# A change to a kernel

A Trainium2 kernel in raw Bass. Each change is traced through the code before it is run; then its result is given, and at the end why.

## The inputs

From the reference program:

~~~python
D_MODEL = 2048
BATCH = 1
SEQ = 256
DEPTH = 1
DEC_BATCH = 8
DEC_SEQ = 8
PAST_LEN = 2048
PAGE_SIZE = 128
HG_HEADS = 8
HG_DK = 128
HG_DV = 128
HG_WIDTH = HG_HEADS * HG_DV
HG_CHUNK = 64
DA_HEADS = 8
DA_DH = 64
DA_DV = 2 * DA_DH
DA_WIDTH = DA_HEADS * DA_DV
N_BUCKETS = 32
REL_MAX_DISTANCE = 128
Q_BLOCK = 128
D_FF = ((8 * D_MODEL // 3 + 255) // 256) * 256
RMS_EPS = 1e-6
NEG_INF = -1e30
_IN_SIZES = (HG_HEADS * HG_DK, HG_HEADS * HG_DK, HG_WIDTH, HG_WIDTH,
             2 * DA_HEADS * DA_DH, 2 * DA_HEADS * DA_DH, DA_WIDTH, D_MODEL, D_MODEL)
IN_SPLIT_POINTS = tuple(int(s) for s in np.cumsum(_IN_SIZES)[:-1])
N_IN = int(sum(_IN_SIZES))
kernel_name = 'hgrn2_diffattn_gated_hybrid_step'
_drawn_inputs = setup_inputs
def setup_inputs(seed: int = 0) -> dict:
    key = jax.random.key(seed)
    ks = jax.random.split(key, 26)
    n_pages = PAST_LEN // PAGE_SIZE
    n_used = DEC_BATCH * n_pages
    n_pool = n_used + max(1, n_used // 4)
    f32 = jnp.float32
    def nrm(k, shape, scale):
        return jax.random.normal(k, shape, f32) * scale
    def gain(k, shape):
        return 1.0 + 0.02 * jax.random.normal(k, shape, f32)
    page_table = jax.random.permutation(ks[5], n_pool)[:n_used].reshape(DEC_BATCH, n_pages).astype(jnp.int32)
    return {
        'x_prompt': nrm(ks[0], (BATCH, SEQ, D_MODEL), 1.0),
        'x_sample': nrm(ks[1], (DEC_BATCH, DEC_SEQ, D_MODEL), 1.0),
        'cache_k': nrm(ks[2], (DEPTH, n_pool, PAGE_SIZE, 2 * DA_HEADS, DA_DH), 1.0),
        'cache_v': nrm(ks[3], (DEPTH, n_pool, PAGE_SIZE, DA_HEADS, DA_DV), 1.0),
        'state_hgrn': nrm(ks[4], (DEPTH, DEC_BATCH, HG_HEADS, HG_DK, HG_DV), 0.5),
        'page_table': page_table,
        'norm_mix_pre': gain(ks[6], (DEPTH, D_MODEL)),
        'norm_mix_post': gain(ks[7], (DEPTH, D_MODEL)),
        'norm_ffn_pre': gain(ks[8], (DEPTH, D_MODEL)),
        'norm_ffn_post': gain(ks[9], (DEPTH, D_MODEL)),
        'w_in': nrm(ks[10], (DEPTH, D_MODEL, N_IN), D_MODEL ** -0.5),
        'hg_lb_logits': nrm(ks[11], (DEPTH + 1, HG_HEADS * HG_DK), 0.1),
        'hg_norm_w': gain(ks[12], (DEPTH, HG_DV)),
        'da_lambda_q1': nrm(ks[13], (DEPTH, DA_DH), 0.1),
        'da_lambda_k1': nrm(ks[14], (DEPTH, DA_DH), 0.1),
        'da_lambda_q2': nrm(ks[15], (DEPTH, DA_DH), 0.1),
        'da_lambda_k2': nrm(ks[16], (DEPTH, DA_DH), 0.1),
        'da_subln_w': gain(ks[17], (DEPTH, DA_DV)),
        'rel_bias_table': nrm(ks[18], (N_BUCKETS, 2 * DA_HEADS), 0.5),
        'w_branch_hg': nrm(ks[19], (DEPTH, HG_WIDTH, D_MODEL), HG_WIDTH ** -0.5),
        'w_branch_da': nrm(ks[20], (DEPTH, DA_WIDTH, D_MODEL), DA_WIDTH ** -0.5),
        'w_out': nrm(ks[21], (DEPTH, D_MODEL, D_MODEL), D_MODEL ** -0.5),
        'w_ffn_up': nrm(ks[22], (DEPTH, D_MODEL, 2 * D_FF), D_MODEL ** -0.5),
        'w_ffn_down': nrm(ks[23], (DEPTH, D_FF, D_MODEL), D_FF ** -0.5),
    }
def setup_inputs(seed=0):
    import zlib
    import numpy as np
    out = dict(_drawn_inputs(seed))
    spreads = {}
    factors = {'norm_mix_post': 3.429,
     'norm_ffn_pre': 3.44,
     'norm_ffn_post': 4.814,
     'hg_norm_w': 6.201,
     'da_subln_w': 4.38}
    for name, (base, spread) in spreads.items():
        noise = np.random.default_rng([zlib.crc32(name.encode()), seed]).standard_normal(out[name].shape)
        drawn = base * np.exp(spread * noise) if base else spread * noise
        out[name] = jnp.asarray(drawn.astype(out[name].dtype))
    for name, factor in factors.items():
        out[name] = (out[name] * factor).astype(out[name].dtype)
    return out
~~~

## The kernel

This version passes the check below. Parts that the changes do not touch are left out, as marked.

~~~python
from contextlib import ExitStack
import concourse.bass as bass
from concourse import mybir
ALU = mybir.AluOpType
ACT = mybir.ActivationFunctionType
AX_X = mybir.AxisListType.X
F32 = mybir.dt.float32
F32R = mybir.dt.float32r
I32 = mybir.dt.int32
P = 128
D_MODEL, D_FF = 2048, 5632
SEQ, NB, NQ = 256, 8, 8
T = SEQ + NB * NQ
HEADS, MAPS, DH, DV = 8, 16, 64, 128
PAGE, PAGES, POOL = 128, 16, 160
PAST = PAGE * PAGES
CHUNK, CHUNKS = 64, T // 64
# ... lines 18 to 39 left out
        self.use, self.ahead = {}, {}
# ... lines 41 to 66 left out
class Steps:
    def __init__(self, sem, names, lead=0):
        self.sem, self.names, self.lead, self.next = sem, names.split(), lead, 0
    def at(self, rnd, name):
        return len(self.names) * (rnd + self.lead) + self.names.index(name) + 1
    def begin(self):
        self.next = 0
    def done(self, ins, name):
        assert self.names[self.next] == name, (self.names[self.next], name)
        self.next += 1
        ins.then_inc(self.sem, 1)
    def last(self, rnd):
        return self.at(rnd, self.names[-1])
def build(nc, xT, ck, cv, st, pt, w_in, w_hg, w_da, w_out, w_up, w_dn, nrm, hgw, lbl, lamv,
          table, c_ident, c_scan, c_causal, c_own, c_pick, c_hot, c_coef,
          y_T, k_T, v_T, h_p, h_s):
    with ExitStack() as ctx:
        def sb(name, shape, dt=F32, where=None):
            return (where or ctx).enter_context(nc.sbuf_tensor(name, shape, dt))
        def sem(name):
            return ctx.enter_context(nc.semaphore(name))
        uT = nc.dram_tensor("uT", (N_U, P, T), F32, kind="Internal").ap()
        bias_rows = nc.dram_tensor("bias_rows", (MAPS, P, BIAS_L), F32, kind="Internal").ap()
        v_rows = nc.dram_tensor("v_rows", (NB * NQ, HEADS, DV), F32, kind="Internal").ap()
        w_hi = [sb(f"w_hi{j}", [P, 1024], F32R) for j in range(HALVES)]
        w_lo = [sb(f"w_lo{j}", [P, 1024], F32R) for j in range(HALVES)]
        ident = sb("ident", [P, P])
# ... lines 94 to 104 left out
        o_hg, o_da = o_all[:, 0:HEADS, :], o_all[:, HEADS:, :]
        stage = [sb(f"stage{j}", [P, 4, T]) for j in range(2)]
        ps = ctx.enter_context(nc.psum_tensor("ps", [P, 8, 512], F32))
# ... lines 108 to 117 left out
        lb_t = sb("lb_t", [P, 8, HEADS], F32, at_in)
# ... lines 119 to 123 left out
        v_all = sb("v_all", [NB * NQ, HEADS * DV], F32, at_x)
# ... lines 125 to 131 left out
        at_r = ExitStack()
        mq, mk, mv = (sb(n, [P, T], F32, at_r) for n in ("mq", "mk", "mv"))
        s0 = sb("s0", [P, NB, DV], F32, at_r)
        mb = sb("mb", [P, 2, 2 * P], F32, at_r)
        q_rows = sb("q_rows", [P, HEADS, 32], F32, at_r)
# ... lines 137 to 143 stand in the diff
        l_all = sb("l_all", [P, 2], F32, at_r)
        w_row = sb("w_row", [P, 1], F32, at_r)
        mx = sb("mx", [P, 4], F32, at_r)
        nmx = sb("nmx", [P, 4], F32, at_r)
        sm = sb("sm", [P, 4], F32, at_r)
        rc = sb("rc", [P, 4], F32, at_r)
        state = sb("state", [P, 2, DV], F32, at_r)
        s_mid = sb("s_mid", [P, DV], F32, at_r)
        q_pad = sb("q_pad", [P, 4, 3 * NQ], F32, at_r)
        i_smp = sb("i_smp", [P, 4, 2, 2 * NQ], F32, at_r)
        kd_smp = sb("kd_smp", [P, 4, 2, 2 * NQ], F32, at_r)
        s_all = sb("s_all", [P, PAST + NQ], F32, at_r)
        n_e = sb("n_e", [P, T], F32, at_r)
# ... lines 157 to 163 left out
        qg_all = sb("qg_all", [P, T + CHUNK], F32, at_h)
        qg = qg_all[:, 0:T]
        v_tok = sb("v_tok", [P, 2, P], F32, at_h)
        i_tok = sb("i_tok", [P, 3, DV], F32, at_h)
        kd_tok = sb("kd_tok", [P, 3, P], F32, at_h)
        i_own = sb("i_own", [P, NB // 2, DV], F32, at_h)
        s_at = sb("s_at", [P, 2, 3 * P], F32, at_h)
        pd2 = sb("pd2", [P, 3 * P], F32, at_h)
        pd = sb("pd", [P, 3 * P], F32, at_h)
        pdt = pd2.rearrange("p (c k) -> p c k", c=3)
        e_neg = pd2[:, 0:T]
# ... lines 175 to 184 stand in the diff
        n_rs, n_rs2 = n_sq[:, 0:T], n_sq[:, T:]
        sq_all = sb("sq_all", [P, T + SEQ], F32, at_mix)
        at_mix.close()
        at_r.close()
        at_in.close()
# ... lines 190 to 196 left out
        s_smp = sb("s_smp", [P, HEADS * NB * NQ], F32, at_branch)
# ... lines 198 to 200 left out
        br_hi = [x_hi[:, 0:HEADS, :], sb("br_hi1", [P, HEADS, T], F32R, at_branch)]
        br_lo = [x_hi[:, HEADS:, :], sb("br_lo1", [P, HEADS, T], F32R, at_branch)]
# ... lines 203 to 230 left out
        u_pe = Steps(sem("u_pe"), "bias ss")
        u_act = Steps(sem("u_act"), "h0 s0 h1 s1 h2 s2 h3 s3 h4 s4 h5 s5 h6 s6 lb_e lam_e h7 s7 root")
        u_vec = Steps(sem("u_vec"), "ones tab l0 l1 a1 l2 a2 l3 a3 l4 a4 l5 a5 lb_max lb_d lam_p lam_d l6 a6 l7 a7 sum bias_vec"
                      " lb_s lb_r lb omlb lam1 lam2 neg cf rs")
        copied = sem("copied")
        bias_stored = sem("bias_stored")
        new_v_turned, new_v_kept, new_v_stored = sem("new_v_turned"), sem("new_v_kept"), sem("new_v_stored")
# ... lines 238 to 244 stand in the diff
        h_pool = Steps(sem("h_pool"), "stored", 1)
        head_stored = sem("head_stored")
        page_used = sem("page_used")
        mix_landed = sem("mix_landed")
        v_n_landed = sem("v_n_landed")
        k_pe = Steps(sem("k_pe"), "new s0 s1 s2 s3", 1)
        k_pool = Steps(sem("k_pool"), "ss", 1)
        k_act = Steps(sem("k_act"), "q silu g0 g1 g2 g3 p sq rt rt_da", 1)
        k_vec = Steps(sem("k_vec"), "new silu m0 m1 m2 near m3 mx nmx r w rs on og rs_da da", 1)
        v_pe = Steps(sem("v_pe"), "pt pn new ot", 1)
        v_act = Steps(sem("v_act"), "p0 pn o ot", 1)
        v_vec = Steps(sem("v_vec"), "p1 o", 1)
        q_zero = sem("q_zero")
        d_pe = Steps(sem("d_pe"), "ss")
        d_act = Steps(sem("d_act"), "h6 hh sq rt dh0 dh1")
        d_vec = Steps(sem("d_vec"), "l6 hl r n dl0 dl1")
        b_act = Steps(sem("b_act"), "e0 e1 e2 e3 hi0 hi1")
        b_vec = Steps(sem("b_vec"), "yh0 yh1 yd0 sum0 lo0 yd1 sum1 lo1")
        gate_landed = [sem(f"gate_landed{b}") for b in range(4)]
        x_back = sem("x_back")
        m_act = Steps(sem("m_act"), "c0 c1 c2 c3 sq")
        m_vec = Steps(sem("m_vec"), "part sum", 1)
        e_pe = Steps(sem("e_pe"), "ss rs")
        l_act = Steps(sem("l_act"), "q0 c0 q1 c1 q2 c2 q3 c3")
        l_vec = Steps(sem("l_vec"), "s0 s1 s2")
        e_act = Steps(sem("e_act"), "rt ha rs h0 h1 sq0 h2 h3 sq1 h4 h5 sq2 h6 h7 sq3 rt2")
        e_vec = Steps(sem("e_vec"), "rs na xa n0 x0 la l0 n1 x1 n2 x2 l1 n3 x3 l2 n4 x4 l3 n5 x5 l4"
                      " t0 n6 x6 l5 n7 x7 l6 t1 l7 t2 t3 sum rs2")
        e_pe2 = Steps(sem("e_pe2"), "ss")
        f_act = Steps(sem("f_act"), "e")
        f_vec = Steps(sem("f_vec"), "g gs u act")
        down_done = sem("down_done")
        g_act = Steps(sem("g_act"), "c0 c1 c2 c3 c4 c5 c6 c7 q0 q1 w")
        g_vec = Steps(sem("g_vec"), "p0 s0 p1 s1")
        t_act = Steps(sem("t_act"), "q0 w0 q1 w1 q2 w2 q3 w3 q4 w4 q5 w5 q6 w6 q7 w7")
        t_vec = Steps(sem("t_vec"), "s0 s1 s2 s3 s4 s5 s6")
        y_pe = Steps(sem("y_pe"), "ss rs p0 p1 p2 p3 p4")
        y_act = Steps(sem("y_act"), "rt y0 y1 y2 y3 y4")
        y_vec = Steps(sem("y_vec"), "rs n0 n1 n2 n3 n4 m5 y5 m6 y6 m7 y7 m8 y8")
# ... lines 284 to 286 left out
        def w_granule(w, q, n):
            return w.rearrange("s q p n -> q s p n")[q][bass.ds(n, 1)].rearrange("a p n -> (a p) n")
# ... lines 289 to 292 left out
        def split_hi(act, r, slot, use, first=False):
# ... lines 294 to 296 left out
            act.activation(w_hi[slot % HALVES][:, :], raw[slot][:, :], ACT.Copy).then_inc(hi_ready, 1)
# ... lines 298 to 302 left out
        def first_hi(act, r, slot, use):
# ... lines 304 to 306 left out
            act.activation(w_hi[slot % HALVES][:, :], raw[slot][:, :], ACT.Copy).then_inc(hi_ready, 1)
# ... lines 308 to 313 left out
        def round_hi(act, r, kind, q):
# ... lines 315 to 317 left out
            act.activation(w_hi[q % HALVES][:, :], raw[ring_of(r).slot[kind, q]][:, :], ACT.Copy).then_inc(hi_ready, 1)
# ... lines 319 to 331 left out
        def products(pe, r, slot, xh, xl, bank, q, nq, free, by_bank=True):
# ... lines 333 to 372 left out
        def in_products(pe, r, q, free, bank=0):
            products(pe, r, q, lambda c: x_hi[:, 2 * q + c, :], lambda c: x_lo[:, 2 * q + c, :], bank, q, 8, free)
        NT = [(0, P), (P, P), (2 * P, CHUNK)]
# ... lines 376 to 391 left out
        def token_roots(act, bank, at):
            act.activation(root[:, 0:2], ps[:, bank:bank + 2, at], ACT.Sqrt, scale=1.0 / D_MODEL, bias=eps_c[:, 0:1])
            return act.activation(root[0:CHUNK, 2:3], ps[0:CHUNK, bank, at + 1:at + 2], ACT.Sqrt, scale=1.0 / D_MODEL,
                                  bias=eps_c[0:CHUNK, 0:1])
        def spread_roots(pe, bank):
            for c, (t0, n) in enumerate(NT):
                ins = pe.matmul(ps[:, bank, t0:t0 + n], root[0:n, c:c + 1].broadcast_to([n, P]), ident[0:n, 0:n],
# ... lines 399 to 402 left out
                pe.matmul(ps[:, 7, 0:P], ones[:, :], ones[:, :], start=True, stop=True)
        def bank_ready(eng, s, m, r_end):
            if m < 3:
                eng.wait_ge(set_done, 3 * s + m + 1)
            else:
                eng.wait_ge(granule_used, r_end)
        CONSTS = 16 * 12
        def head_loads(pool, h):
            pool.wait_ge(h_pe.sem, h_pe.at(h - 1, "vk"))
            pool.wait_ge(h_vec.sem, h_vec.at(h - 1, "nmax"))
            for dst, tile in ((mq, DQT), (mk, DKT), (mv, DVT)):
                pool.dma_start(dst[:, :], uT[bass.ds(tile + h, 1)].rearrange("a p t -> (a p) t")).then_inc(head_landed, 16)
            for m in range(2):
                skew = bass.AP(bias_rows.tensor, (2 * h + m) * (P * BIAS_L) + P - 1,
                               [[BIAS_L - 1, P], [1, 2 * P]])
                pool.dma_start(mb[:, m, :], skew).then_inc(head_landed, 16)
        def state_load(pool, h):
            pool.wait_ge(h_vec.sem, h_vec.at(h, "nmax"))
            pool.dma_start(s0[:, :, :], st.rearrange("b h p v -> h p b v")[
                bass.ds(h, 1)].rearrange("a p b v -> (a p) b v")).then_inc(s0_landed, 16)
        def read_set(dve, s, to, stored, bank=0):
# ... lines 424 to 431 left out
        def act_head(act, q, h):
            x = stage[0]
            if q == 1:
                h_act.begin()
                act.wait_ge(set_out, 4 * hg_set(h) + 2)
                act.wait_ge(h_pool.sem, h_pool.last(h - 1))
                h_act.done(act.activation(kin[:, :], x[:, 1, :], ACT.Sigmoid), "ef")
            if q == 2:
                act.wait_ge(h_pe.sem, h_pe.at(h, "vk"))
                h_act.done(act.activation(v_tok[:, :, :], ps[:, 6, 0:2 * P].rearrange("p (c d) -> p c d", c=2),
                                          ACT.Copy), "tok")
                act.wait_ge(h_vec.sem, h_vec.at(h, "kin"))
                h_act.done(act.activation(lg[:, :], fg[:, :], ACT.Ln), "lg")
            if q == 3:
# ... lines 446 to 448 left out
                h_act.done(act.activation(kd[:, :], lg[:, :], ACT.Exp), "eG")
# ... lines 450 to 455 left out
                h_act.done(ins, "p")
            if q == 4:
                act.wait_ge(h_pe.sem, h_pe.at(h, "i_t"))
                h_act.done(by_token(act, i_tok, 6, 2), "i_tok")
            if q == 5:
                act.wait_ge(h_pe.sem, h_pe.at(h, "kd_t"))
                h_act.done(by_token(act, kd_tok, 4, 3), "kd_tok")
            if q == 6:
                act.wait_ge(h_pe.sem, h_pe.at(h, "o_s0"))
                h_act.done(act.activation(i_tok[:, 2, :], ps[:, 6, 2 * P:3 * P], ACT.Copy), "i_smp")
                act.wait_ge(h_pe.sem, h_pe.at(h, "pd_t"))
                h_act.done(act.activation(pdt[:, :, :], ps[:, 5, 0:3 * P].rearrange("p (c d) -> p c d", c=3),
                                          ACT.Copy), "pdt")
            if q == 7:
                act.wait_ge(h_pe.sem, h_pe.at(h, "pv"))
                h_act.done(act.activation(o_da[:, bass.ds(h, 1), 0:SEQ].rearrange("p a t -> p (a t)"),
                                          ps[:, 6, 0:SEQ], ACT.Copy), "o_att")
        def by_token(act, dst, bank, blocks):
            return act.activation(dst[:, 0:blocks, :], ps[:, bank, 0:blocks * P].rearrange("p (c d) -> p c d", c=blocks),
                                  ACT.Copy)
        kg_smp = kg[:, KG_SMP:].rearrange("p (j s t) -> p j s t", j=4, s=2)
# ... lines 477 to 480 left out
        def vec_head(dve, q, h):
# ... lines 482 to 485 left out
            if q == 1:
                h_vec.begin()
                dve.wait_ge(set_out, 4 * hg_set(h) + 3)
                h_vec.done(dve.tensor_copy(i_smp[:, :, 1, :], by_four(x[:, 2, :])), "i_smp")
                dve.wait_ge(h_act.sem, h_act.at(h, "ef"))
                chain(dve.tensor_scalar(fg[:, :], kin[:, :], omlb[:, bass.ds(h, 1)], lb[:, bass.ds(h, 1)],
                                        ALU.mult, ALU.add), "fg")
                h_vec.done(dve.tensor_scalar(kin[:, :], fg[:, :], -1.0, 1.0, ALU.mult, ALU.add), "kin")
                dve.wait_ge(h_pe.sem, h_pe.at(h, "scores"))
# ... lines 495 to 506 left out
            if q == 2:
                dve.wait_ge(h_act.sem, h_act.at(h, "lg"))
                chain(dve.tensor_tensor_scan(G[:, :], scan_keep[:, :], lg[:, :], 0.0, ALU.mult, ALU.add), "G")
                for t0, k, n in ((0, SEQ // CHUNK, CHUNK), (SEQ, NB, NQ)):
# ... lines 511 to 514 left out
            if q == 3:
                dve.wait_ge(h_act.sem, h_act.at(h, "eG"))
                dve.tensor_tensor(qg[:, :], x[:, 0, :], eG[:, :], ALU.mult)
                four = kg[:, 0:6 * CHUNK].rearrange("p (b s t) -> p b s t", b=2, s=3)[:, :, 0:3:2, :]
                dve.tensor_tensor(four, by_chunks(e_neg), by_chunks(kin), ALU.mult)
                dve.tensor_tensor(kg_smp[:, :, 1, :], by_four(e_neg), by_four(kin), ALU.mult)
                dve.tensor_tensor(kd_smp[:, :, 1, :], by_four(kd), by_four(kin), ALU.mult)
                chain(dve.tensor_tensor(kd[:, 0:SEQ], kd[:, 0:SEQ], kin[:, 0:SEQ], ALU.mult), "qk")
                for c in (0, 2):
                    own_end, next_end = (eG[:, CHUNK * k + CHUNK - 1:CHUNK * k + CHUNK] for k in (c, c + 1))
                    at, pair = KG_AT[c], KG_PAIR[c + 1]
                    dve.tensor_scalar(kg[:, pair:pair + CHUNK], kg[:, at:at + CHUNK], own_end, None, ALU.mult)
                    now = slice(CHUNK * c, CHUNK * c + CHUNK)
                    dve.tensor_scalar(kd[:, now], kd[:, now], next_end, None, ALU.mult)
                dve.tensor_scalar(qg_all[:, T:], qg[:, 3 * CHUNK:SEQ], eG[:, 3 * CHUNK - 1:3 * CHUNK], None, ALU.mult)
                q_smp = qg[:, SEQ:T].rearrange("p (j g t) -> p j g t", g=2, t=NQ)
                q_at = q_pad[:, :, :]
                q_two = bass.AP(q_at.tensor, q_at.offset, [list(q_at.ap[0]), [3 * NQ, 4], [2 * NQ, 2], [1, NQ]])
                h_vec.done(dve.tensor_copy(q_two, q_smp), "qkd")
            if q == 4:
                dve.wait_ge(h_act.sem, h_act.at(h, "p"))
# ... lines 536 to 545 left out
            def new_state(b, bank):
                for k in range(4 * b, 4 * b + 4):
                    last = SEQ + NQ * k + NQ - 1
                    ins = dve.scalar_tensor_tensor(s0[:, k, :], s0[:, k, :], eG[:, last:last + 1],
                                                   ps[:, bank, k % 4 * DV:(k % 4 + 1) * DV], ALU.mult, ALU.add)
                return ins
            if q == 5:
                dve.wait_ge(h_pe.sem, h_pe.at(h, "a"))
                dve.sem_inc(passed, 1)
                h_vec.done(dve.copy_predicated(aT[:, :], causal[:, :], ps[:, 5, 0:T]), "aT")
            if q == 6:
                third, fourth = (eG[:, CHUNK * c + CHUNK - 1:CHUNK * c + CHUNK] for c in (2, 3))
                dve.wait_ge(h_pe.sem, h_pe.at(h, "ds"))
                chain(dve.tensor_copy(state[:, 0, :], ps[:, 4, 0:DV]), "st1")
                chain(dve.tensor_scalar(s_mid[:, :], state[:, 0, :], third, None, ALU.mult), "mid")
                h_vec.done(dve.scalar_tensor_tensor(state[:, 1, :], s_mid[:, :], fourth, ps[:, 4, DV:2 * DV],
                                                    ALU.mult, ALU.add), "st2")
                dve.wait_ge(h_act.sem, h_act.at(h, "i_smp"))
                h_vec.done(dve.tensor_tensor(
                    i_own[:, :, :], i_tok[:, 2:3, :].broadcast_to([P, NB // 2, DV]),
                    own[:, :].unsqueeze(2).broadcast_to([P, NB // 2, DV]), ALU.mult), "own")
            if q == 9:
                dve.wait_ge(h_pe.sem, h_pe.at(h, "o"))
                h_vec.done(dve.tensor_copy(o_hg[:, bass.ds(h, 1), :].rearrange("p a t -> p (a t)"),
                                           ps[:, 4, 0:T]), "o")
            if q == 10:
                dve.wait_ge(h_pe.sem, h_pe.at(h, "ds_s"))
                new_state(0, 6)
                h_vec.done(new_state(1, 5), "s_new")
        def pe_head(pe, q, h):
            x = stage[0]
            span = [slice(CHUNK * c, CHUNK * (c + 1)) for c in range(CHUNKS)]
            def to_tokens(src, samples, bank):
                pe.sem_inc(passed, 1)
                for j, tokens in enumerate((src[:, 0:P], src[:, P:SEQ], samples.rearrange("p j s t -> p (j s t)"))):
                    ins = pe.transpose(ps[:, bank, j * P:(j + 1) * P], tokens, ident[:, :])
                return ins
            if q == 0:
# ... lines 584 to 597 stand in the diff
                pe.wait_ge(h_act.sem, h_act.at(h, "tok"))
                h_pe.done(to_tokens(x[:, 2, :], i_smp[:, :, :, :], 6), "i_t")
# ... lines 600 to 609 stand in the diff
                for j in range(3):
                    ins = pe.transpose(ps[:, 5, j * P:(j + 1) * P], pd[:, j * P:(j + 1) * P], ident[:, :])
                h_pe.done(ins, "pd_t")
            if q == 7:
                pe.wait_ge(h_act.sem, h_act.at(h, "o_att"))
                pe.wait_ge(h_vec.sem, h_vec.at(h, "own"))
                for b in range(2):
                    t = slice(CHUNK * b, CHUNK * b + CHUNK)
                    ins = pe.matmul(ps[:, 6 - b, :], kd_tok[t, 2, :], i_own[t, :, :], start=True, stop=True)
# ... lines 619 to 634 stand in the diff
                pe.matmul(ps[:, 6, P:2 * P], v_tok[:, 0, :], pdt[:, 1, :], start=True, stop=False)
                h_pe.done(pe.matmul(ps[:, 6, P:2 * P], v_tok[:, 1, :], pdt[:, 2, :], start=False, stop=True), "pv")
                pe.wait_ge(h_vec.sem, h_vec.at(h, "st2"))
                pe.matmul(ps[:, 4, 0:P], i_tok[:, 0, :], aT[:, 0:P], start=True, stop=True)
                pe.matmul(ps[:, 4, P:SEQ], i_tok[:, 1, :], aT[:, P:SEQ], start=True, stop=False)
                third = qg_all[:, 2 * CHUNK:3 * CHUNK]
                later = bass.AP(third.tensor, third.offset, [list(third.ap[0]), [T - 2 * CHUNK, 2], [1, CHUNK]])
                pe.matmul(ps[:, 4, P:SEQ], state[:, 0, :], later, start=False, stop=True)
                h_pe.done(pe.matmul(ps[:, 4, SEQ:T], i_tok[:, 2, :], aT[:, SEQ:T], start=True, stop=True), "o")
        def store_set(pool, s, at, tile):
            pool.wait_ge(set_out, 4 * s + 4)
            pool.dma_start(uT[bass.ds(tile, 4)].rearrange("c p t -> p c t"), stage[at][:, :, :]).then_inc(u_stored, 16)
        HEAD_STORES = 16 * 2
        def pool_head(pool, h):
            one = bass.ds(h, 1)
            pool.wait_ge(h_vec.sem, h_vec.at(h, "s_new"))
            pool.sem_inc(passed, 1)
# ... lines 652 to 667 left out
        def sync_round(sp, r):
            ring, page_of = ring_of(r), {}
            for kind, q in ring.slot:
                slot = ring.slot[kind, q]
                if kind in "KV":
                    if kind == "K":
                        page_of[q] = sp.value_load(pages[0:1, bass.ds(r * PAGES + q, 1)], min_val=0, max_val=POOL - 1)
                    page = page_of[q]
                    src = (ck if kind == "K" else cv)[bass.ds(page, 1)].rearrange("a p n -> (a p) n")
# ... lines 677 to 681 left out
        def act_pages(act, r, what):
            if what == "q":
                k_act.begin()
                v_act.begin()
                act.wait_ge(mix_landed, MIX_LOADS)
                for m in range(2):
                    own = slice(DH * m, DH * m + DH)
                    act.activation(by_head(q_rows[own, :, :], NQ * m, 64, 48),
                                   q_all[own, :, bass.ds(NQ * r, NQ)].rearrange("p (j e) q -> p j e q", e=2),
                                   ACT.Copy, scale=SCALE)
                k_act.done(act.activation(k_own[:, :, :], k_all[:, :, bass.ds(NQ * r, NQ)], ACT.Copy), "q")
# ... lines 693 to 702 left out
            elif what == "sq":
                act.wait_ge(h_vec.sem, h_vec.at(r, "o"))
                act.activation(n_rs, o_hg[:, bass.ds(r, 1), :].rearrange("p a t -> p (a t)"), ACT.Square)
                k_act.done(act.activation(n_rs2, o_da[:, bass.ds(r, 1), 0:SEQ].rearrange("p a t -> p (a t)"),
                                          ACT.Square), "sq")
            elif what == "rt":
                act.wait_ge(k_pool.sem, k_pool.at(r, "ss"))
                k_act.done(act.activation(n_rs, sq_all[:, 0:T], ACT.Sqrt, scale=1.0 / DV, bias=eps_c[:, 0:1]), "rt")
                k_act.done(act.activation(n_rs2, sq_all[:, T:], ACT.Sqrt, scale=1.0 / DV,
# ... lines 712 to 714 left out
                k_act.done(act.activation(n_e[:, :], stage[0][:, 3, :], ACT.Sigmoid), "silu")
            elif what == "p0":
                act.wait_ge(v_pe.sem, v_pe.at(r, "pt"))
                v_act.done(act.activation(p_keys[:, 0:8, :], ps[:, 6:8, :].rearrange("p b n -> p (b n)").rearrange(
# ... lines 719 to 725 stand in the diff
                v_act.done(act.activation(o_rows[:, :], ps[:, 6, 0:2 * DV], ACT.Copy, scale=w_row[:, 0:1]), "o")
            else:
                act.wait_ge(v_pe.sem, v_pe.at(r, "ot"))
                v_act.done(act.activation(o_second[:, :, :].rearrange("p (j e) q -> p j e q", e=2),
                                          by_head(ps[:, 6, 2 * DV:4 * DV], NQ, 32, DV + 16), ACT.Copy), "ot")
        def vec_pages(dve, r, what):
# ... lines 732 to 734 left out
            o = o_hg[:, bass.ds(r, 1), :].rearrange("p a t -> p (a t)")
            o2 = o_da[:, bass.ds(r, 1), 0:SEQ].rearrange("p a t -> p (a t)")
            if what == "new":
                k_vec.begin()
                v_vec.begin()
# ... lines 740 to 771 left out
            else:
                dve.wait_ge(v_act.sem, v_act.at(r, "ot"))
                v_vec.done(dve.tensor_tensor(
                    o_da[:, :, bass.ds(SEQ + NQ * r, NQ)].rearrange("p (j e) q -> p j e q", e=2),
                    o_second[:, :, :].rearrange("p (j e) q -> p j e q", e=2),
                    by_head(ps[:, 6, 2 * DV:4 * DV], 0, 32, DV + 16), ALU.add), "o")
        def new_scores(pe, r):
            k_pe.begin()
            v_pe.begin()
# ... lines 781 to 787 left out
        def scores(pe, r, g):
# ... lines 789 to 801 left out
        def turn(pe, r):
            pe.wait_ge(k_act.sem, k_act.at(r, "p"))
            pe.wait_ge(h_vec.sem, h_vec.last(r))
            for t in range(PAGES):
                ins = pe.transpose(ps[:, (6, 7, 4, 5)[t // 4], t % 4 * P:(t % 4 + 1) * P],
                                   s_all[:, t * PAGE:(t + 1) * PAGE], ident[:, :])
            v_pe.done(ins, "pt")
        def turn_new(pe, r):
            pe.wait_ge(v_act.sem, v_act.at(r, "p0"))
            v_pe.done(pe.transpose(ps[0:NQ, 7, 0:P], s_all[:, PAST:], ident[:, :]), "pn")
        def values(pe, r, g):
            for p in range(QUAD * g, QUAD * g + QUAD):
                if p == PAGES // 2:
                    pe.wait_ge(v_vec.sem, v_vec.at(r, "p1"))
                if p == PAGES - 1:
                    pe.wait_ge(v_act.sem, v_act.at(r, "pn"))
# ... lines 818 to 820 left out
                for j in range(4):
                    ins = pe.matmul(ps[32 * j:32 * j + 32, 6, 0:2 * DV], p_keys[:, p, 32 * j:32 * j + 32],
                                    raw[slot][:, 2 * DV * j:2 * DV * (j + 1)], start=p == 0, stop=False)
# ... lines 824 to 829 left out
        def turn_back(pe, r):
            pe.wait_ge(v_act.sem, v_act.at(r, "o"))
# ... lines 832 to 941 left out
        def pe_gates(pe, r):
            for q in range(8):
# ... lines 944 to 947 left out
                if q in (1, 3, 5):
                    scores(pe, r, q // 2)
                pe_behind(pe, q, r)
        def pe_round(pe, r):
# ... lines 952 to 955 left out
            scores(pe, r, 3)
# ... lines 957 to 972 left out
        def pe_last(pe):
            r = LAST
            pe_gates(pe, r)
            scores(pe, r, 3)
# ... lines 977 to 988 left out
        def pool_round(pool, r):
            state_load(pool, r)
            if not isinstance(r, int):
                head_loads(pool, r + 1)
            store_set(pool, gate_set(r), 1, GATE + 4 * r)
# ... lines 994 to 1000 stand in the diff
            pool.sem_inc(passed, 1)
            k_pool.done(pool.partition_all_reduce(sq_all[:, :], n_sq[:, :], channels=P, reduce_op=bass.bass_isa.ReduceOp.add), "ss")
            pool.wait_ge(head_stored, HEAD_STORES * (r + 1))
            pool.sem_inc(h_pool.sem, 1)
        MIX_LOADS = 16 * 4
        BLOCKS = D_MODEL // 512
# ... lines 1007 to 1015 left out
        def act_gate_in(act, i, b):
            if b == 0:
                b_act.begin()
            act.wait_ge(gate_landed[b], 16 * i + 16)
            b_act.done(act.activation(G4[b], G4[b], ACT.Sigmoid), f"e{b}")
        def act_merged(act, i, e):
            j = 4 * (2 * i + e)
            act.wait_ge(b_vec.sem, b_vec.at(i, f"sum{e}"))
            b_act.done(act.activation(in_halves(m_hi[:, j:j + 4, :]), by_parity(G4[e]), ACT.Copy), f"hi{e}")
        def act_pair(act, i):
            for k in range(8 if i == 0 else 0, 16):
# ... lines 1027 to 1031 left out
                if i == 0 and k == 8:
                    act_gate_in(act, 0, 0)
                    for b in range(2):
                        act.wait_ge(d_vec.sem, d_vec.at(0, "n"))
                        d_act.done(act.activation(in_halves(br_hi[1][:, half[b], :]), by_parity(o_da[:, half[b], :]), ACT.Copy,
# ... lines 1037 to 1043 left out
        def act_samples(act):
            act.wait_ge(v_vec.sem, v_vec.at(NB - 1, "o"))
            d_act.done(act.activation(s_smp.rearrange("p (h t) -> p h t", h=HEADS), o_da[:, :, SEQ:], ACT.Square), "sq")
            for k in (6, 7):
                branch_hi(act, 0, k)
            act.wait_ge(d_pe.sem, d_pe.at(0, "ss"))
            d_act.done(act.activation(s_smp.rearrange("p (b t) -> p b t", b=4), ps[:, 0:4, T:T + P], ACT.Sqrt,
                                      scale=1.0 / DV, bias=eps_c[:, 0:1]), "rt")
# ... lines 1052 to 1065 left out
        def vec_pair(dve, i):
            for k in range(8 if i == 0 else 0, 16):
# ... lines 1068 to 1072 left out
                if k == (5 if i else 8):
                    b_vec.begin()
# ... lines 1075 to 1091 left out
        def vec_samples(dve):
# ... lines 1093 to 1097 left out
            d_vec.done(dve.scalar_tensor_tensor(
                o_da[:, :, SEQ:], o_da[:, :, SEQ:], hg_w[:, 1:2], s_smp.rearrange("p (h t) -> p h t", h=HEADS),
# ... lines 1100 to 1149 left out
        def act_set_out(act, s):
            m_act.begin()
            for m in range(4):
                bank_ready(act, SETS_IN + s, m, R_OUT + 8 * s + 8)
                act.sem_inc(passed, 1)
# ... lines 1155 to 1158 left out
            act.sem_inc(passed, 1)
# ... lines 1160 to 1217 left out
        def act_hidden(act, j, at=0):
# ... lines 1219 to 1226 left out
        def e_act_root(act):
            act.wait_ge(e_pe2.sem, e_pe2.at(0, "ss"))
# ... lines 1229 to 1233 left out
        def vec_hidden(dve, j, at=0):
# ... lines 1235 to 1400 left out
        def act_rest(act):
# ... lines 1402 to 1410 left out
            act.wait_ge(e_pe.sem, e_pe.at(0, "ss"))
# ... lines 1412 to 1437 left out
            def granule(pas, k, r, slot, use, q):
# ... lines 1439 to 1444 left out
                act.activation(w_hi[slot % HALVES][:, :], raw[slot][:, :], ACT.Copy).then_inc(hi_ready, 1)
# ... lines 1446 to 1453 left out
            act.wait_ge(y_pe.sem, y_pe.at(0, "ss"))
# ... lines 1455 to 1462 left out
        def vec_rest(dve):
# ... lines 1464 to 1466 left out
            dve.sem_inc(m_vec.sem, len(m_vec.names))
# ... lines 1468 to 1652 left out
        def _(act):
            for steps in (h_act, k_act, v_act):
                act.sem_inc(steps.sem, len(steps.names))
            act.wait_ge(u_vec.sem, u_vec.at(0, "ones"))
            act.activation(lam_s[:, 6:7], eps_c[:, 0:1], ACT.Copy)
            act.wait_ge(gain_landed, 16)
            for q in range(8):
                act.wait_ge(x_landed[q], 16)
                for g in (2 * q, 2 * q + 1):
                    ins = act.activation(in_halves(x_hi[:, g, :]), by_parity(x_raw[:, g, :]), ACT.Copy, scale=nrm_w[:, 0, g:g + 1])
# ... lines 1663 to 1674 left out
            act.wait_ge(u_pe.sem, u_pe.at(0, "ss"))
# ... lines 1676 to 1682 left out
            for n in range(SETS_U - 1, FIRST):
# ... lines 1684 to 1686 left out
                act.activation(v_all[:, 512 * v:512 * v + 512], ps[0:NB * NQ, 4 + v, :], ACT.Copy).then_inc(new_v_kept, 1)
# ... lines 1688 to 1695 left out
        def _(dve):
# ... lines 1697 to 1699 left out
            for steps in (h_vec, k_vec, v_vec):
                dve.sem_inc(steps.sem, len(steps.names))
# ... lines 1702 to 1736 left out
            u_vec.done(dve.tensor_tensor(x_sum[:, :], x_sq[0][:, 0, :], x_sq[0][:, 1, :], ALU.add), "sum")
            dve.wait_ge(u_pe.sem, u_pe.at(0, "bias"))
            u_vec.done(dve.tensor_copy(bias_vec[:, :], ps[0:MAPS, 6, 0:BIAS_L]), "bias_vec")
            lower_bounds_end()
            for q in range(AHEAD):
# ... lines 1742 to 1748 stand in the diff
                for q in range(first, 8):
                    if q == max(first, 2):
                        read_set(dve, n - 1, at, n, bank)
                    split_lo(dve, 8 * n + q, q)
# ... lines 1753 to 1764 left out
        def _(pe):
            for steps in (h_pe, k_pe, v_pe):
                pe.sem_inc(steps.sem, len(steps.names))
            def plain(n, v=None):
                for q in range(8):
                    in_products(pe, 8 * n + q, q, lambda m: pe.wait_ge(set_out, 4 * n + m - 3))
                    if q == 3 and v is not None:
                        pe.wait_ge(set_out, 4 * n)
                        for m in range(4):
                            ins = pe.transpose(ps[0:NB * NQ, 4 + v, m * P:(m + 1) * P], stage[v][:, m, SEQ:T], ident[:, :])
# ... lines 1775 to 1784 left out
            u_pe.done(pe.matmul(ps[:, 7, 0:T], ones[:, :], x_sum[:, :], start=True, stop=True), "ss")
# ... lines 1786 to 1798 left out
            pe.wait_ge(new_v_kept, 2)
            with pe.Fori(0, LAST) as r:
                pe_round(pe, r)
            pe_last(pe)
            pe_rest(pe)
        @block.gpsimd
        def _(pool):
            pool.sem_inc(h_pool.sem, 1)
            pool.sem_inc(k_pool.sem, 1)
            pool.sem_inc(stage_free, 2)
            pool.wait_ge(x_landed[2], 16)
            for dst, src in ((lb_t[:, 0:2, :], lbl), (lam_in[:], lamv.broadcast_to([P, 4, DH])), (coef[:], c_coef),
                             (ident[:], c_ident), (hot[:], c_hot), (tab[0:32, :], table), (scan_keep[:], c_scan),
                             (causal[:], c_causal), (own[:], c_own), (aT[:], c_pick), (hg_w[:], hgw), (pages[:], pt)):
                pool.dma_start(dst, src).then_inc(const_landed, 16)
            for n in range(SETS_U):
                store_set(pool, n, n % 2, 4 * n)
# ... lines 1816 to 1819 left out
                pool.sem_inc(stage_free, 1)
# ... lines 1821 to 1828 left out
            pool.dma_start(v_rows.rearrange("t h d -> t (h d)"), v_all[:, :]).then_inc(new_v_stored, 16)
# ... lines 1830 to 1843 left out
def kernel(**inputs):
# ... lines 1845 to 1855 left out
    both = [t.reshape(2, HEADS, DH).transpose(1, 0, 2).reshape(-1) for t in (dq, dk)]
    hg = np.stack([t.reshape(HEADS, P) for t in (hq, hf, hi, ho)], 1).reshape(-1)
    gate = np.stack([t.reshape(4, 512) for t in (gh, gd)], 1).reshape(-1)
    turns = np.stack([gate.reshape(NB, 512), np.roll(hg.reshape(HEADS, 512), -1, 0)], 1).reshape(-1)[:-512]
    columns = np.concatenate(both + [dv, hg[:512], turns])
    scan = np.ones((P, T), np.float32)
    scan[:, 0:SEQ:CHUNK] = 0
    scan[:, SEQ::NQ] = 0
    i = np.arange(CHUNK)
# ... lines 1865 to 1876 left out
    for t in range(CHUNK):
# ... lines 1878 to 1882 left out
    arrays = {
        "xT": np.concatenate([a["x_prompt"][0], a["x_sample"].reshape(NB * NQ, D_MODEL)]).T.reshape(KT, P, T),
        "ck": a["cache_k"][0].reshape(POOL, PAGE, 2, HEADS, DH).transpose(0, 2, 4, 3, 1).reshape(POOL, P, HEADS * PAGE),
        "cv": a["cache_v"][0].reshape(POOL, PAGE, HEADS * DV),
# ... lines 1887 to 1894 left out
        "table": a["rel_bias_table"].reshape(32, 2, HEADS).transpose(0, 2, 1).reshape(32, MAPS),
# ... lines 1896 to 1900 left out
    outs = {"y_T": (KT, P, T), "k_T": (HEADS, P, T), "v_T": (HEADS, DV, T), "h_p": (HEADS, P, DV),
            "h_s": (NB, HEADS, P, DV)}
# ... lines 1903 to 1909 left out
    k = r["k_T"].reshape(HEADS, 2, DH, T).transpose(3, 1, 0, 2).reshape(T, MAPS, DH)
# ... lines 1911 to 1915 left out
~~~

## The check

Each version is built for the chip and then run in the instruction-level simulator with its race detector on. The run must end, and the outputs must be finite and agree with the reference within bounds. A version can fail by a data race, a semaphore race, a deadlock, NaN or inf, wrong values, a read of memory that it has not written, or a refusal by the build. The simulator fills memory that was never written with NaN and refuses most reads of bytes that still belong to an earlier tile.

## Change 1, to the kernel above

~~~diff
--- before.py
+++ after.py
@@ -137,7 +137,7 @@
         q_all = sb("q_all", [P, HEADS, NB * NQ], F32, at_r)
         k_all = sb("k_all", [P, HEADS, NB * NQ], F32, at_r)
         k_own = sb("k_own", [P, HEADS, NQ], F32, at_r)
-        p_new = sb("p_new", [NQ, P], F32, at_r)
+        p_new = sb("p_new", [P, P], F32, at_r)
         near = sb("near", [P, NEAR], F32, at_r)
         far = sb("far", [P, 2], F32, at_r)
         mxk = sb("mxk", [P, 6], F32, at_r)
@@ -175,10 +175,11 @@
         kg = sb("kg", [P, 4 * P], F32, at_h)
         KG_AT = {0: 0, 1: 128, 2: 192, 3: 320}
         KG_PAIR, KG_SMP = {1: 64, 3: 256}, 384
+        KG_FROM = {0: 0, 1: 64, 2: 192, 3: 256}
         at_h.close()
         at_mix = ExitStack()
         p_keys = sb("p_keys", [P, PAGES, P], F32, at_mix)
-        v_new = sb("v_new", [NQ, HEADS * DV], F32, at_mix)
+        v_new = sb("v_new", [P, HEADS * DV], F32, at_mix)
         o_rows = sb("o_rows", [P, 2 * DV], F32, at_mix)
         o_second = sb("o_second", [P, HEADS, NQ], F32, at_mix)
         n_sq = sb("n_sq", [P, T + SEQ], F32, at_mix)
@@ -238,7 +239,7 @@
         head_landed = sem("head_landed")
         HEAD_LOADS = 16 * 5
         s0_landed = sem("s0_landed")
-        h_pe = Steps(sem("h_pe"), "scores vk i_t kd_t a ds o_s0 pd_t pv o ds_s", 1)
+        h_pe = Steps(sem("h_pe"), "vk scores i_t kd_t a o_s0 ds pd_t pv o ds_s", 1)
         h_act = Steps(sem("h_act"), "ef tok lg eG p i_tok kd_tok i_smp pdt o_att", 1)
         h_vec = Steps(sem("h_vec"), "i_smp fg kin s max nmax G Gd qk qkd rc rcl pd2 pd aT st1 mid st2 own o s_new", 1)
         passed = sem("passed")
@@ -584,14 +585,14 @@
                 h_pe.begin()
                 pe.wait_ge(head_landed, HEAD_LOADS * (h + 1))
                 pe.wait_ge(v_vec.sem, v_vec.last(h - 1))
+                for j in range(2):
+                    ins = pe.transpose(ps[:, 6, j * P:(j + 1) * P], mv[:, j * P:(j + 1) * P], ident[:, :])
+                h_pe.done(ins, "vk")
                 for m in range(2):
                     own_q, own_k = mq[DH * m:DH * m + DH, :], mk[DH * m:DH * m + DH, :]
                     pe.matmul(ps[:, 4 + m, 0:P], own_q[:, 0:P], own_k[:, 0:P], start=True, stop=True)
                     ins = pe.matmul(ps[:, 4 + m, P:3 * P], own_q[:, P:SEQ], own_k[:, 0:SEQ], start=True, stop=True)
                 h_pe.done(ins, "scores")
-                for j in range(2):
-                    ins = pe.transpose(ps[:, 6, j * P:(j + 1) * P], mv[:, j * P:(j + 1) * P], ident[:, :])
-                h_pe.done(ins, "vk")
             if q == 1:
                 pe.wait_ge(set_out, 4 * hg_set(h) + 3)
                 pe.wait_ge(h_vec.sem, h_vec.at(h, "i_smp"))
@@ -600,10 +601,8 @@
             if q == 3:
                 pe.wait_ge(h_vec.sem, h_vec.at(h, "qkd"))
                 h_pe.done(to_tokens(kd, kd_smp[:, :, :, :], 4), "kd_t")
-                for c in (0, 2):
-                    pe.matmul(ps[0:CHUNK, 5, span[c]], kg[:, KG_AT[c]:KG_AT[c] + CHUNK], qg[:, span[c]], start=True, stop=True)
-                for c in (1, 3):
-                    pe.matmul(ps[:, 5, span[c]], kg[:, KG_PAIR[c]:KG_PAIR[c] + P], qg[:, span[c]], start=True, stop=True)
+                for c in range(4):
+                    pe.matmul(ps[:, 5, span[c]], kg[:, KG_FROM[c]:KG_FROM[c] + P], qg[:, span[c]], start=True, stop=True)
                 h_pe.done(pe.matmul(ps[:, 5, SEQ:T], kg[:, KG_SMP:KG_SMP + P], qg[:, SEQ:T], start=True, stop=True), "a")
             if q == 5:
                 pe.wait_ge(h_vec.sem, h_vec.at(h, "aT"))
@@ -619,16 +618,16 @@
                 h_pe.done(ins, "ds_s")
         def pe_behind(pe, q, h):
             if q == 3:
-                pe.wait_ge(h_act.sem, h_act.at(h, "kd_tok"))
-                for k in range(2):
-                    ins = pe.matmul(ps[:, 4, k * DV:(k + 1) * DV], kd_tok[:, k, :], i_tok[:, k, :], start=True, stop=True)
-                h_pe.done(ins, "ds")
                 pe.wait_ge(s0_landed, 16 * h + 16)
                 for g in range(2):
                     for j in range(4):
                         ins = pe.matmul(ps[32 * j:32 * j + 16, 6, 2 * P:3 * P], q_pad[:, j, NQ * g:NQ * g + 16],
                                         s0[:, 2 * j + g, :], start=g == 0, stop=g == 1)
                 h_pe.done(ins, "o_s0")
+                pe.wait_ge(h_act.sem, h_act.at(h, "kd_tok"))
+                for k in range(2):
+                    ins = pe.matmul(ps[:, 4, k * DV:(k + 1) * DV], kd_tok[:, k, :], i_tok[:, k, :], start=True, stop=True)
+                h_pe.done(ins, "ds")
             if q == 5:
                 pe.wait_ge(h_act.sem, h_act.at(h, "pdt"))
                 pe.matmul(ps[:, 6, 0:P], v_tok[:, 0, :], pdt[:, 0, :], start=True, stop=True)
@@ -719,7 +718,7 @@
                     "p (c k) -> p c k", c=8), ACT.Copy), "p0")
             elif what == "pn":
                 act.wait_ge(v_pe.sem, v_pe.at(r, "pn"))
-                v_act.done(act.activation(p_new[:, :], ps[0:NQ, 7, 0:P], ACT.Copy), "pn")
+                v_act.done(act.activation(p_new[0:NQ, :], ps[0:NQ, 7, 0:P], ACT.Copy), "pn")
             elif what == "o":
                 act.wait_ge(v_pe.sem, v_pe.at(r, "new"))
                 act.wait_ge(k_vec.sem, k_vec.at(r, "w"))
@@ -994,7 +993,7 @@
             pool_head(pool, r)
             pool.wait_ge(u_stored, 16 * (SETS_U + 1) + 16 * r)
             pool.sem_inc(stage_free, 1)
-            pool.dma_start(v_new[:, :], v_rows.rearrange("(b q) h d -> b q (h d)", q=NQ)[
+            pool.dma_start(v_new[0:NQ, :], v_rows.rearrange("(b q) h d -> b q (h d)", q=NQ)[
                 bass.ds(r, 1)].rearrange("a q d -> (a q) d")).then_inc(v_n_landed, 16)
             k_pool.begin()
             pool.wait_ge(k_act.sem, k_act.at(r, "sq"))
@@ -1742,7 +1741,7 @@
                 split_lo(dve, 8 + q, q)
             dve.wait_ge(u_act.sem, u_act.at(0, "root"))
             chain(dve.reciprocal(rs_all[:, :], rs_all[:, :]), "rs")
-            for padded in (q_pad[:, :, :], i_smp[:, :, 0, :], kd_smp[:, :, 0, :], kg_smp[:, :, 0, :]):
+            for padded in (p_new[:, :], q_pad[:, :, :], i_smp[:, :, 0, :], kd_smp[:, :, 0, :], kg_smp[:, :, 0, :]):
                 dve.memset(padded, 0.0)
             dve.memset(q_rows[:, :, :], 0.0).then_inc(q_zero, 1)
             def set_lo(n, at, first=0, bank=0):
~~~

### Trace

1. The hunks in order.
 - `p_new` goes from `[NQ, P]` to `[P, P]` (512 bytes per partition either way).
 - `KG_FROM` is added, and `v_new` goes from `[NQ, 1024]` to `[P, 1024]`.
 - The `h_pe` names become `vk scores i_t kd_t a o_s0 ds ...`.
 - In `pe_head` q 0, the transposes of `mv` into bank 6 precede the score matmuls into banks 4 and 5.
 - In q 3, the four chunk products into bank 5 all take 128 columns of `kg`.
 - In `pe_behind` q 3, the `o_s0` block (bank 6, columns 256:384) precedes the `kd_tok` wait and the `ds` block (bank 4).
 - ACT and the DMA name `p_new[0:NQ, :]` and `v_new[0:NQ, :]`.
 - `p_new` joins the memset list.

2. Names against issue order. `done` asserts the sequence. PE issues vk, scores (q 0), i_t (q 1), kd_t, a (q 3), then o_s0, ds (`pe_behind` q 3), then pd_t, pv, o, ds_s. This matches the new string, and the length stays 11, so the lead and `at` keep their meaning. No assertion trips.

3. Does `vk` before `scores` let `head_loads` overwrite `mq` and `mk` early? It waits on `h_pe.at(h - 1, "vk")`, which no longer covers the scores. It also waits on `h_vec.at(h - 1, "nmax")`. DVE runs `dve.wait_ge(h_pe.sem, h_pe.at(h, "scores"))` in q 1, and `nmax` stands after it in the counted list. So `nmax` implies that the scores completed, and `mv` is covered by `vk`. The loads are safe.

4. `tok` waits on `vk` and can now run while scores are written. It reads bank 6, while scores write 4 and 5. The write of `v_tok` still follows `pe.wait_ge(v_vec.sem, v_vec.last(h - 1))`, through PE. No shared bank results.

5. The chunk products. c=0 reads `kg[:, 0:128]`: chunk 0 at 0:64 and its scaled copy at 64:128. c=1 reads 64:192, c=2 reads 192:320, c=3 reads 256:384. The DVE writes to `four` put chunks at 0, 128, 192, 320; the loop over c in (0, 2) writes 64:128 and 256:320. All precede `qkd`, which PE awaits. Rows 64 to 127 of columns 0:64 and 128:192 in bank 5 now receive finite products instead of stale scores.
 `copy_predicated(aT, causal, ps[:, 5, 0:T])` already ranged over those places, where stale scores would have been wrong values, so the mask has to exclude them. The operands have 128 rows and at most 128 stationary columns, which is legal.

6. The padded rows of `p_new` and `v_new`. The lines that multiply them (824 to 829) are left out. `p_new` rows 8 to 127 receive 0.0 from the memset in the prologue; ACT then writes only rows 0 to 7. `v_new` rows 8 to 127 have no write under that name: the DMA fills `v_new[0:NQ, :]`, and the memset list omits `v_new`. If the unseen matmul takes `v_new[:, ...]`, it reads bytes of `at_h` tiles over which `at_mix` lies.
 Multiplied by zero, finite leftovers vanish, but such a read would be of another tile's data. The old shapes make `[:, ...]` natural, but the line is unseen. This stays a possible fault, not a shown one.

7. Could the `p_new` zeros be overwritten later in the prologue, for example by `v_all` in `at_x`? The offsets of `at_x` against `at_r` rest on left-out lines, so this cannot be decided. Free sizes per partition do not grow, so no space sum is needed.

8. The `o_s0` move. Before, the order was `pe.wait_ge(h_act.sem, h_act.at(h, "kd_tok"))`, ds, then the s0 wait and `o_s0`. That wait also covered everything earlier in `h_act`: `ef tok lg eG p i_tok kd_tok`. Now `o_s0` has only `pe.wait_ge(s0_landed, 16 * h + 16)` in front.

9. Which ACT access to bank 6 did the old wait cover? ACT at q 4 does `by_token(act, i_tok, 6, 2)`, reading `ps[:, 6, 0:256]` after waiting only on `i_t`. `o_s0` writes `ps[32j:32j+16, 6, 256:384]` in all four quadrants. The bytes are disjoint, but bank and quadrants are shared. The Trainium skill's PSUM page states that two engines in one bank and quadrant at once raise a collision even at disjoint columns, and that guarding goes by bank.

10. Does another printed wait order `i_tok` before `o_s0`? For h = 0 the lead adds 11 to every `h_pe` count and 10 to every `h_act` count. `i_tok` is then `h_act` value 16 and `kd_tok` 17.
 - PE at q 3 waits on `qkd`, which needs DVE to pass `eG` (14).
 - `s0_landed` 16 comes from `state_load`, which waits on `nmax`, and that stems from scores.
 Neither reaches 16. A middle head, h = 3, gives the same relation at 46 against 44, and the last head, h = 7, at 86 against 84.

11. Could the weight path order them? `products` for granule 3 needs `hi_ready` from ACT. ACT queues in program order, and the call sites of `act_head` and `round_hi` are left out. `i_tok` belongs to ACT's q 4, whereas PE's place is q 3, so granule 3 need not follow it. `scores(pe, r, 1)` also runs at q 3 before `pe_behind` and may wait on ACT's `g0`, but its body is left out. No printed line closes the gap.

12. Inside bank 6, the third `i_t` block is written by PE before `o_s0`, and TensorE matmuls complete in program order. `i_smp` then reads after `o_s0`. `ds` into bank 4 still follows `kd_tok`, and `pv` into bank 6 follows `pdt`, which is after `i_smp`. DVE `st1` waits on `ds`. Only the `i_tok` read is exposed.

13. Weighing. The reorder of `vk`, the wider chunk products and the step names close. The lost `kd_tok` wait leaves ACT's `i_tok` read of bank 6 and PE's `o_s0` write with no printed order; a race detector can report that in the first head. The unwritten rows of `v_new` come second, later in the round and on an unseen line. The forecast is a data race by PSUM bank conflict, with doubt because hidden waits on ACT might order the pair.

Verdict before the run: it fails with a data race (chance of passing: 32 in 100).

### Result

The version failed with a data race.

~~~text
PsumBankConflict: PSUM bank conflict (core 0): PE WRITE(ps) and the earlier Activation READ(ps) both use PSUM bank 6, partitions 0-31, and nothing orders them: the earlier instruction is Activation instruction #107 and engine PE is only synchronized with Activation instructions through #105.
Prior Instruction I-2124 : ACT Activation wait:S[h_pe]>=R[Activation_tmp_2121] out=[dt.float32@i_tok_set:[[384, 128], [1, 256]]] in=[dt.float32@ps_set+3072:[[4096, 128], [1, 256]], 0, 1, 0] func=ActivationFunctionType.Copy  update:S[h_act]++1
Current Instruction I-6458 :  PE Matmult wait:S[s0_landed]>=R[PE_tmp_6455] out=[dt.float32@ps_set+3328:[[4096, 16], [1, 128]]] in=[dt.float32@s0_set:[[1024, 128], [1, 128]], dt.float32@q_pad_set:[[96, 128], [1, 16]]] start_tensor_calc=True stop_tensor_calc=False tile_size=(128, 32) tile_position=(0, 0) 
~~~

## Trying a fix

Step 9 found this fault: Activation #107 is the `i_tok` read of bank 6, columns 0:256, and I-6458 the first `o_s0` matmul at `ps_set+3328`, partitions 0-31. PE knows Activation only through #105. A wait on `i_tok` before `o_s0` supplies the order and keeps the move.

~~~diff
--- before.py
+++ after.py
@@ -619,4 +619,5 @@
         def pe_behind(pe, q, h):
             if q == 3:
+                pe.wait_ge(h_act.sem, h_act.at(h, "i_tok"))
                 pe.wait_ge(s0_landed, 16 * h + 16)
                 for g in range(2):
~~~

`i_tok` increments `h_act` when its read of bank 6 completes, so all `o_s0` matmuls come after it. It precedes `kd_tok`, which PE awaited at this same place before the change, so no new cycle of waits arises. The step lists stay as they are. The remaining risk is the padded rows: `v_new` rows 8 to 127 hold leftovers, and `p_new` zeros must survive the prologue. Those rest on left-out lines, but leftovers of written tiles are likely finite. Chance of passing: 77 in 100.

The patched version read memory that it had not written, or went out of bounds.

~~~text
RuntimeError: Attempt to read data for sbuf tensor v_new (id: 88) accessed memory that's potentially conflicting with
  - i_tok (line 85, 
~~~

### A second try, on top of the first

The first fault is gone: no bank conflict is reported, and the hidden one of step 6 now shows. A read of `v_new` meets bytes of `i_tok`; the message is cut after "line 85". `v_new` has 128 rows, but `v_new[0:NQ, :]` fills only 8. `at_mix` lies over the closed `at_h`, where `by_token` and `i_smp` write `i_tok` again for each head. Rows 8 to 127 therefore still hold bytes of `i_tok`. The widened shape set this off; the left-out line likely takes `v_new[:, ...]` with `p_new[:, ...]`. One prologue memset of `v_new` would be overwritten, and a memset each round needs its own semaphore. Only NQ = 8 rows carry data, so the two shapes, which must match, return to NQ rows, and the `p_new` memset loses its purpose. The reorders and `KG_FROM` stay.

~~~diff
--- before.py
+++ after.py
@@ -138,5 +138,5 @@
         k_all = sb("k_all", [P, HEADS, NB * NQ], F32, at_r)
         k_own = sb("k_own", [P, HEADS, NQ], F32, at_r)
-        p_new = sb("p_new", [P, P], F32, at_r)
+        p_new = sb("p_new", [NQ, P], F32, at_r)
         near = sb("near", [P, NEAR], F32, at_r)
         far = sb("far", [P, 2], F32, at_r)
@@ -180,5 +180,5 @@
         at_mix = ExitStack()
         p_keys = sb("p_keys", [P, PAGES, P], F32, at_mix)
-        v_new = sb("v_new", [P, HEADS * DV], F32, at_mix)
+        v_new = sb("v_new", [NQ, HEADS * DV], F32, at_mix)
         o_rows = sb("o_rows", [P, 2 * DV], F32, at_mix)
         o_second = sb("o_second", [P, HEADS, NQ], F32, at_mix)
@@ -1743,5 +1743,5 @@
             dve.wait_ge(u_act.sem, u_act.at(0, "root"))
             chain(dve.reciprocal(rs_all[:, :], rs_all[:, :]), "rs")
-            for padded in (p_new[:, :], q_pad[:, :, :], i_smp[:, :, 0, :], kd_smp[:, :, 0, :], kg_smp[:, :, 0, :]):
+            for padded in (q_pad[:, :, :], i_smp[:, :, 0, :], kd_smp[:, :, 0, :], kg_smp[:, :, 0, :]):
                 dve.memset(padded, 0.0)
             dve.memset(q_rows[:, :, :], 0.0).then_inc(q_zero, 1)
~~~

With 8 rows in both tiles, whole-tile reads cover only what ACT and the DMA write, as in the passing kernel. Bytes per partition, 512 and 4096, do not change, so no offset moves. The slices `p_new[0:NQ, :]` and `v_new[0:NQ, :]` stay legal. The `i_tok` wait stays. What remains is a late fault in the reordered steps or in the wider `kg` products, whose extra places the `causal` mask must exclude; the risk is small. Chance of passing: 91 in 100.

The patched version passed the check.

The run confirms that the `i_tok` wait together with the 8-row tiles passes the check; the patched version was not run on a chip. The patch cures both faults. It gives up the padding to 128 rows, while the reorders and `KG_FROM` stay. That the left-out matmul takes both whole tiles was a guess at left-out lines. A memset of `v_new` in each round would need an ordering before the read, but not a semaphore of its own: a step added to an existing list such as `k_vec` could signal it. No run tested the `p_new` shape or the dropped memset alone; the shape must match that of `v_new`, but the dropped memset is not proven necessary.

## Why change 1 failed

The rule for the first fault is in the message and in the Trainium skill's PSUM page: different engines sharing a bank and quadrant need an ordering, whatever the columns. Before the change, the `kd_tok` wait supplied it, because ACT finishes `i_tok` first. On a chip the overlap would do harm: that page measured TensorE writes against ScalarE reads at disjoint columns raising `PSUM_COLLISION`, and colliding readers mostly getting wrong data.

The rule for the second fault is that, for most reads, every byte an instruction reads must have been written under that tile's own name since an earlier tile last held the place. Before the change, `v_new` had as many rows as the DMA fills.

The trace in hindsight. The forecast was right. Steps 8 to 10 decided the first fault and hold: the counts for `i_tok`, 16, 46 and 86 for heads 0, 3 and 7, exceed those for `eG`, 14, 44 and 84.

Step 11 rested on left-out lines, namely the bodies of `scores` and `products` and the call sites of `act_head`; the first message settles that nothing in them orders the pair.

Step 6 left the rows of `v_new` as a possible fault. The run of the first try settles it: the read reaches bytes of `i_tok`. The patched version has no such gap, because `v_new` again has only the rows that the DMA writes. Step 7's question about the zeros of `p_new` stays undecided; it no longer matters, since the memset of `p_new` is gone.

To carry over. When a PE block moves ahead of a semaphore wait, list every earlier access by another engine that the wait also covered, and compare it with the moved block: in PSUM by bank and quadrant, not by columns, and in SBUF by bytes. When a tile gains rows over memory that another tile writes again each round, find the write that fills them each round.
